# A change to a kernel

A Trainium2 kernel in Tile. Each change is traced through the code before it is run; then its result is given, and at the end why.

## The inputs

From the reference program:

~~~python
D_MODEL = 2048
BATCH = 1
SEQ = 256
DEPTH = 1
HEAD_DIM = 128
MIX_WIDTH = D_MODEL
NSA_HEADS = MIX_WIDTH // 2 // HEAD_DIM
NSA_KV_GROUPS = 2
NSA_HPG = NSA_HEADS // NSA_KV_GROUPS
MOBA_HEADS = MIX_WIDTH // 2 // HEAD_DIM
CMP_LEN = 32
CMP_STRIDE = 16
CMP_HIDDEN = HEAD_DIM
SEL_LEN = 64
SEL_TOPK = 16
WINDOW = 512
MOBA_BLOCK = 256
MOBA_TOPK = 3
D_FF = 4 * D_MODEL
ROPE_THETA = 10000.0
EPS = 1e-6
NSA_Q_CHUNK = 64
MOBA_Q_CHUNK = 16
NSA_Q_W = NSA_HEADS * HEAD_DIM
NSA_KV_W = NSA_KV_GROUPS * HEAD_DIM
NSA_GATE_W = 3 * NSA_HEADS
MOBA_W = MOBA_HEADS * HEAD_DIM
IN_WIDTHS = (NSA_Q_W,) + (NSA_KV_W,) * 6 + (NSA_GATE_W, MOBA_W, MOBA_W, MOBA_W)
IN_COLS = sum(IN_WIDTHS)
kernel_name = 'hymba_nsa_moba_sandwich_adaln_block'
_drawn_inputs = setup_inputs
def setup_inputs(seed: int = 0) -> dict:
    key = jax.random.key(seed)
    ks = jax.random.split(key, 18)
    nrm = lambda k, shape, s: jax.random.normal(k, shape, jnp.float32) * s
    L = DEPTH
    return {
        'x': nrm(ks[0], (BATCH, SEQ, D_MODEL), 1.0),
        'c': nrm(ks[1], (BATCH, D_MODEL), 1.0),
        'w_ada': nrm(ks[2], (L, D_MODEL, 6 * D_MODEL), 0.5 * D_MODEL ** -0.5),
        'b_ada': nrm(ks[3], (L, 6 * D_MODEL), 0.01),
        'pre_norm_mix': 1.0 + nrm(ks[4], (L, D_MODEL), 0.05),
        'post_norm_mix': 1.0 + nrm(ks[5], (L, D_MODEL), 0.05),
        'w_in': nrm(ks[6], (L, D_MODEL, IN_COLS), D_MODEL ** -0.5),
        'cmp_k_pos': nrm(ks[7], (L, CMP_LEN, HEAD_DIM), 0.1),
        'cmp_k_w1': nrm(ks[8], (L, CMP_LEN * HEAD_DIM, CMP_HIDDEN), (CMP_LEN * HEAD_DIM) ** -0.5),
        'cmp_k_w2': nrm(ks[9], (L, CMP_HIDDEN, HEAD_DIM), CMP_HIDDEN ** -0.5),
        'cmp_v_pos': nrm(ks[10], (L, CMP_LEN, HEAD_DIM), 0.1),
        'cmp_v_w1': nrm(ks[11], (L, CMP_LEN * HEAD_DIM, CMP_HIDDEN), (CMP_LEN * HEAD_DIM) ** -0.5),
        'cmp_v_w2': nrm(ks[12], (L, CMP_HIDDEN, HEAD_DIM), CMP_HIDDEN ** -0.5),
        'w_o': nrm(ks[13], (L, MIX_WIDTH, D_MODEL), MIX_WIDTH ** -0.5),
        'pre_norm_ffn': 1.0 + nrm(ks[14], (L, D_MODEL), 0.05),
        'post_norm_ffn': 1.0 + nrm(ks[15], (L, D_MODEL), 0.05),
        'w_up': nrm(ks[16], (L, D_MODEL, D_FF), D_MODEL ** -0.5),
        'w_down': nrm(ks[17], (L, D_FF, D_MODEL), D_FF ** -0.5),
    }
def setup_inputs(seed=0):
    import zlib
    import numpy as np
    out = dict(_drawn_inputs(seed))
    spreads = {}
    factors = {'b_ada': 3.394,
     'pre_norm_mix': 4.004,
     'post_norm_mix': 3.463,
     'cmp_k_pos': 8.0,
     'cmp_v_pos': 9.184,
     'pre_norm_ffn': 3.57,
     'post_norm_ffn': 3.918}
    for name, (base, spread) in spreads.items():
        noise = np.random.default_rng([zlib.crc32(name.encode()), seed]).standard_normal(out[name].shape)
        drawn = base * np.exp(spread * noise) if base else spread * noise
        out[name] = __import__('jax').numpy.asarray(drawn.astype(out[name].dtype))
    for name, factor in factors.items():
        out[name] = (out[name] * factor).astype(out[name].dtype)
    return out
~~~

## The kernel

This version passes the check below. Parts that the changes do not touch are left out, as marked.

~~~python
from contextlib import ExitStack
import numpy as np
import concourse.bacc as _bacc
import concourse.bass as bass
import concourse.tile as tile
from concourse import mybir
from concourse._compat import with_exitstack
from concourse.bass_utils import run_bass_kernel_spmd as _run
from concourse.masks import make_identity
F32 = mybir.dt.float32
F32R = mybir.dt.float32r
BF16 = mybir.dt.bfloat16
AF = mybir.ActivationFunctionType
ALU = mybir.AluOpType
AX = mybir.AxisListType
P = 128
T = 256
NT = T // P
D = 2048
KD = D // P
FF = 4 * D
KF = FF // P
HD = 128
NH = 8
NG = 2
HPG = NH // NG
EPS = 1e-6
NEG = -1e30
CLEN = 32
CSTR = 16
NCMP = 16
QSCALE = HD ** -0.5
ROPE_THETA = 10000.0
KC0 = NH * HD
KW0 = KC0 + 4 * NG * HD
GW = 3 * NH
WIDE = 2 * NG * HD + GW
MB0 = KW0 + WIDE
IN_COLS = MB0 + 3 * NH * HD
M_MODS = (2, 4, 4, 4, 2)
M_PLAIN = 2
M_DIRECT = (3, 7, 11)
F_MODS = (4, 4, 4, 4)
F_GROUPS = ((0, 4), (4, 8), (8, 12), (12, 16))
F_FIRST = 1
F_AT = (0, 1, 2)
GATE_K = 54
DOWN_SPARE = (61, 63)
MM_BANKS = 5
RAWBUFS = 5
WBUFS = 5
AHEAD = 4
class Unit:
    def __init__(self, load=None, prep=None, main=None, w=0, free=None):
        self.load, self.prep, self.main, self.w, self.free = load, prep, main, w, free
        self.rel = w
class Stream:
    def __init__(self):
        self.units = []
        self.side = []
        self.rate = 1
    def add(self, units):
        self.units.extend(units)
    def step(self, n=None):
        n = self.rate if n is None else n
        while self.side and n:
            try:
                next(self.side[0])
                n -= 1
            except StopIteration:
                self.side.pop(0)
    def drain(self):
        while self.side:
            self.step(1)
    def attend(self, gen, rate):
        self.side.append(gen)
        self.rate = rate
    def run(self):
        us = self.units
        nl = npr = raws = held = 0
        for j, u in enumerate(us):
            while True:
                moved = False
                while nl < len(us) and (us[nl].load is None or raws < RAWBUFS):
                    if us[nl].load is not None:
                        us[nl].load()
                        raws += 1
                    nl += 1
                    moved = True
                if npr < nl and npr <= j + AHEAD and held + us[npr].w <= WBUFS:
                    v = us[npr]
                    if v.prep is not None:
                        v.prep()
                    held += v.w
                    if v.free == "prep":
                        raws -= 1
                    npr += 1
                    moved = True
                if not moved:
                    break
            assert npr > j
            if u.main is not None:
                u.main()
            held -= u.rel
            raws -= u.free == "main"
def spread(base, extra, first, last):
    out = list(base[:first])
    n = len(extra)
    at = [first + (i * (last - first)) // max(n, 1) for i in range(n)]
    i = 0
    for j in range(first, len(base) + 1):
        while i < n and at[i] <= j:
            out.extend(extra[i])
            i += 1
        if j < len(base):
            out.append(base[j])
    while i < n:
        out.extend(extra[i])
        i += 1
    return out
@with_exitstack
def tile_adaln_block(ctx: ExitStack, tc: tile.TileContext, x, c, w_ada, b_ada, g_pm, g_qm, w_in,
                     ck_pos, ck_w1, ck_w2, cv_pos, cv_w1, cv_w2, w_o, g_pf, g_qf, w_up, w_down,
                     rope, out):
    nc = tc.nc
    x, w_ada, w_in, w_o, w_up, w_down, out = (a[0] for a in (x, w_ada, w_in, w_o, w_up, w_down, out))
    cp = ctx.enter_context(tc.tile_pool(name="cp", bufs=1))
    accp = ctx.enter_context(tc.tile_pool(name="accp", bufs=16))
    stp = ctx.enter_context(tc.tile_pool(name="stp", bufs=16))
    wp = ctx.enter_context(tc.tile_pool(name="wp", bufs=WBUFS))
    gp = ctx.enter_context(tc.tile_pool(name="gp", bufs=1))
    sm = ctx.enter_context(tc.tile_pool(name="sm", bufs=2))
    psp = ctx.enter_context(tc.tile_pool(name="psp", bufs=1, space=bass.MemoryType.PSUM))
    def chunk(name):
        return accp.tile([P, NT, 512], F32, tag="acc", name=name)
    def bank(name):
        return psp.tile([P, 512], F32, tag="sd", bufs=8 - MM_BANKS, name=name)
    def mbank(name):
        return psp.tile([P, 512], F32, tag="mm", bufs=MM_BANKS, name=name)
    def pair(name, dt=F32):
        return stp.tile([P, 2, T], dt, tag="st", name=name)
    def rawtile(name):
        return wp.tile([P, 2048], F32, tag="raw", bufs=RAWBUFS, name=name)
    def sigmoid_parts(dst, src):
        nc.vector.tensor_scalar(dst, src, -87.0, None, ALU.max)
        nc.scalar.activation(dst, dst, AF.Exp, scale=-1.0)
        nc.vector.tensor_scalar(dst, dst, 1.0, None, ALU.add)
    ident = cp.tile([P, P], F32, name="ident")
    make_identity(nc, ident)
    mhalf = cp.tile([P, 1], F32, name="mhalf")
    nc.gpsimd.memset(mhalf, -0.5)
    one = cp.tile([P, 1], F32, name="one")
    nc.gpsimd.memset(one, 1.0)
    cola = cp.tile([P, P], F32, name="cola")
    colb = cp.tile([P, 64], F32, name="colb")
    csil = cp.tile([P, KD], F32, name="csil")
    stagea = accp.tile([P, P], F32, tag="acc", name="stagea")
    stageb = accp.tile([64, P], F32, tag="acc", name="stageb")
    stagec = accp.tile([16, P], F32, tag="acc", name="stagec")
    nc.scalar.dma_start(stagec, c.rearrange("b (r p) -> (b r) p", p=P))
    nc.scalar.dma_start(stagea[0:96, :], b_ada.rearrange("b (r p) -> (b r) p", p=P))
    nc.scalar.dma_start(stagea[96:112, :], g_pm.rearrange("b (r p) -> (b r) p", p=P))
    nc.scalar.dma_start(stagea[112:128, :], g_pf.rearrange("b (r p) -> (b r) p", p=P))
    with tc.high_priority():
        pc = bank("pconst0")
        nc.tensor.transpose(pc[:, 0:16], stagec, ident[0:16, 0:16])
        sigmoid_parts(csil, pc[:, 0:KD])
        nc.vector.reciprocal(csil, csil)
        nc.vector.tensor_mul(csil, csil, pc[:, 0:KD])
    def columns():
        pa = bank("pconst2")
        nc.tensor.transpose(pa[:, 0:P], stagea, ident)
        nc.vector.tensor_copy(cola, pa[:, 0:P])
        for i in (1, 4):
            scale = cola[:, i * KD:(i + 1) * KD]
            nc.vector.tensor_scalar(scale, scale, 1.0, None, ALU.add)
    onesr = cp.tile([P, P], F32R, name="onesr")
    identb = cp.tile([P, P], BF16, name="identb")
    sel4 = cp.tile([P, 32], F32, name="sel4")
    mask = cp.tile([P, NT, NCMP + T], BF16, name="mask")
    rp = cp.tile([P, NT, 2, HD], F32, name="rp")
    w2 = cp.tile([P, 2, HD], F32, name="w2")
    def mask_constants():
        maskf = accp.tile([P, NT, NCMP + T], F32, tag="acc", name="maskf")
        nc.gpsimd.memset(maskf, 0.0)
        for t in range(NT):
            nc.gpsimd.affine_select(
                out=maskf[:, t, 0:NCMP], in_=maskf[:, t, 0:NCMP], compare_op=ALU.is_ge, fill=NEG,
                base=t * P - (CLEN - 1), pattern=[[-CSTR, NCMP]], channel_multiplier=1)
            nc.gpsimd.affine_select(
                out=maskf[:, t, NCMP:], in_=maskf[:, t, NCMP:], compare_op=ALU.is_ge, fill=NEG,
                base=t * P, pattern=[[-1, T]], channel_multiplier=1)
        nc.scalar.copy(mask, maskf)
    def late_constants():
        nc.sync.dma_start(rp, rope)
        nc.sync.dma_start(w2[:, 0, :], ck_w2[0])
        nc.sync.dma_start(w2[:, 1, :], cv_w2[0])
        nc.sync.dma_start(stageb[0:32, :], ck_pos[0])
        nc.sync.dma_start(stageb[32:64, :], cv_pos[0])
        nc.scalar.activation(onesr, ident, AF.Identity, bias=1.0, scale=0.0)
        nc.scalar.copy(identb, ident)
        mask_constants()
        nc.vector.tensor_add(sel4, ident[:, 0:32], ident[:, 32:64])
        nc.vector.tensor_add(sel4, sel4, ident[:, 64:96])
        nc.vector.tensor_add(sel4, sel4, ident[:, 96:128])
        pb = bank("pconst")
        nc.tensor.transpose(pb[:, 0:64], stageb, ident[0:64, 0:64])
        nc.scalar.copy(colb, pb[:, 0:64])
    posk, posv = colb[:, 0:32], colb[:, 32:64]
    stream = Stream()
    def rstd_of(name, parts):
        r = sm.tile([P, 1], F32, tag="rstd", bufs=4, name=name)
        if parts.shape[1] > 1:
            nc.vector.tensor_reduce(r, parts, axis=AX.X, op=ALU.add)
            src = r
        else:
            src = parts
        nc.vector.tensor_scalar(r, src, 1.0 / D, EPS, ALU.mult, ALU.add)
        nc.gpsimd.tensor_tensor(r, r, mhalf, ALU.pow)
        return r
    def transposed(name, src, xt, t):
        for q in range(4):
            b = bank(f"{name}_{q}")
            for i in range(4):
                k = 4 * q + i
                nc.tensor.transpose(b[:, i * P:(i + 1) * P], src(k), ident)
            for j in range(2):
                nc.scalar.copy(xt[2 * q + j][:, :, t * P:(t + 1) * P],
                               b[:, j * 256:(j + 1) * 256].rearrange("p (k q) -> p k q", k=2))
    def gemv_units(name, c0, width, both, krows, acc, first, direct=None):
        units = []
        nj = 2 if both else 1
        for i in range(KD // krows):
            st = {}
            def load(i=i, st=st):
                st["raw"] = rawtile(f"{name}{i}")
                src = w_ada[i * krows * P:(i + 1) * krows * P, c0:c0 + nj * D].rearrange(
                    "(k p) (j c) -> p k j c", p=P, j=nj)[:, :, :, 0:width]
                v = st["raw"][:, 0:krows * nj * width].rearrange(
                    "p (k j c) -> p k j c", k=krows, j=nj)
                for kk in range(krows):
                    nc.sync.dma_start(v[:, kk], src[:, kk])
            def prep(i=i, st=st):
                n = nj * width
                if i == 0:
                    first()
                for kk in range(krows):
                    k = i * krows + kk
                    w = st["raw"][:, kk * n:(kk + 1) * n]
                    if direct is not None and k in M_DIRECT:
                        direct(k, w)
                        continue
                    if k == 0 and not acc.seeded:
                        nc.vector.tensor_scalar(acc.t, w, csil[:, 0:1], None, ALU.mult)
                        continue
                    step = n // (2 if acc.seeded else 1)
                    for j in range(0, n, step):
                        part = acc.t[:, j:j + step]
                        nc.vector.scalar_tensor_tensor(part, w[:, j:j + step], csil[:, k:k + 1],
                                                       part, ALU.mult, ALU.add)
            units.append(Unit(load, prep, None, free="prep"))
        return units
    class Acc:
        def __init__(self, seeded):
            self.seeded, self.t = seeded, None
    def mod_units(tag, k0, nk, xt, stat):
        name = f"mod{tag}{k0}"
        acc = Acc(False)
        base = 0 if tag == "m" else 3 * D
        b0, g0 = (0, 6 * KD) if tag == "m" else (3 * KD, 7 * KD)
        gcol = cola[:, g0:g0 + KD]
        bias = cola[:, b0:b0 + 2 * KD].rearrange("p (s k) -> p s k", s=2)
        W = nk * P
        def first():
            if tag == "f" and k0 == 0:
                acc.t = chunk(name).rearrange("p a b -> p (a b)")[:, 0:2 * W]
            else:
                acc.t = gp.tile([P, 2 * W], F32, tag="ga", name=name)
        ks = slice(k0, k0 + nk)
        sums = {}
        def column_sums(w, v, stop):
            if "b" not in sums:
                sums["b"] = bank(f"{name}t")
                nc.tensor.matmul(sums["b"][:, 0:2 * nk].rearrange("p (s k) -> p s k", s=2), ident,
                                 bias[:, :, ks], start=True, stop=False, skip_group_check=True)
            for i in range(2 * nk):
                nc.tensor.matmul(sums["b"][:, i:i + 1], w[:, i * P:(i + 1) * P], v,
                                 start=False, stop=stop, skip_group_check=True)
        def direct(k, w):
            column_sums(w, csil[:, k:k + 1], False)
        units = gemv_units(name, base + k0 * P, W, True, min(1024 // W, 4), acc, first,
                           direct if tag == "m" and k0 == 0 else None)
        def reduce():
            red = sm.tile([P, 2 * nk], F32, tag="red", bufs=3, name=f"{name}red")
            if tag == "f" or k0:
                with tc.high_priority():
                    for i0 in range(0, 2 * nk, 4):
                        n = min(4, 2 * nk - i0)
                        b = bank(f"{name}t{i0}")
                        for i in range(n):
                            nc.tensor.transpose(b[:, i * P:(i + 1) * P],
                                                acc.t[:, (i0 + i) * P:(i0 + i + 1) * P], ident)
                        nc.vector.tensor_reduce(red[:, i0:i0 + n],
                                                b[:, 0:n * P].rearrange("p (k q) -> p k q", k=n),
                                                axis=AX.X, op=ALU.add)
                    nc.vector.tensor_add(red.rearrange("p (s k) -> p s k", s=2),
                                         red.rearrange("p (s k) -> p s k", s=2), bias[:, :, ks])
                    nc.vector.tensor_mul(red[:, nk:], red[:, nk:], gcol[:, ks])
                return lambda k: (red[:, k - k0:k - k0 + 1], red[:, nk + k - k0:nk + k - k0 + 1])
            with tc.high_priority():
                column_sums(acc.t, one, True)
                b = sums["b"]
                nc.vector.tensor_mul(red[:, nk:], b[:, nk:2 * nk], gcol[:, ks])
                nc.vector.tensor_copy(red[:, 0:nk], b[:, 0:nk])
            return lambda k: (red[:, k - k0:k - k0 + 1], red[:, nk + k - k0:nk + k - k0 + 1])
        def main():
            of = reduce()
            with tc.high_priority():
                for k in range(k0, k0 + nk):
                    xv = xt[k // 2]
                    if tag == "m" and k0 == 0 and k % 2:
                        shift, scale = of(k)
                        nc.vector.tensor_scalar(xv[:, k % 2, :], xv[:, k % 2, :], scale, shift,
                                                ALU.mult, ALU.add)
                    else:
                        modulate(xv[:, k % 2, :], xv[:, k % 2, :], *of(k))
                    if k % 2 and not (tag == "m" and k < M_PLAIN):
                        stat[k // 2] = (pair(f"{name}hi{k}", F32R), pair(f"{name}lo{k}", F32R))
                        split2(xv, *stat[k // 2])
        last = Unit(None, None, main)
        last.reduce = reduce
        units.append(last)
        return [[u] for u in units]
    def modulate(dst, src, shift, scale):
        nc.scalar.activation(dst, src, AF.Identity, bias=shift, scale=scale)
    def split2(src, hi, lo):
        nc.scalar.copy(hi, src)
        nc.vector.tensor_sub(lo, src, hi.bitcast(F32))
    def gate_units(tag, gpost, hold, whole=True):
        name = f"gate{tag}"
        acc = Acc(True)
        base = 2 * D if tag == "m" else 5 * D
        def first():
            acc.t = gp.tile([P, D], F32, tag="ga", name=name)
            nc.gpsimd.memset(acc.t, 0.0)
            nc.sync.dma_start(acc.t[0:1, :], b_ada[:, base:base + D])
        units = gemv_units(name, base, D, False, 1, acc, first)
        st = {}
        def load():
            st["raw"] = rawtile(f"{name}post")
            nc.sync.dma_start(st["raw"], gpost.partition_broadcast(P))
        def part(q):
            b = bank(f"{name}b{q}")
            qs = slice(q * 512, (q + 1) * 512)
            hi, lo = (pair(f"{name}{n}{q}", F32R).rearrange("p a b -> p (a b)") for n in ("hi", "lo"))
            split2(acc.t[:, qs], hi, lo)
            nc.tensor.matmul(b, onesr, hi, start=True, stop=False)
            nc.tensor.matmul(b, onesr, lo, start=False, stop=True)
            nc.vector.tensor_mul(acc.t[:, qs], b, st["raw"][:, qs])
            hold["G"] = acc.t
        def main():
            for q in range(4):
                part(q)
        hold["part"] = part
        if whole:
            units.append(Unit(load, None, main, free="main"))
        else:
            units.append(Unit(load))
        return [[u] for u in units]
    def weight_units(name, wap, ks, col0, parts, stat, ps_of, done, spare=(), plain=0):
        ncol = parts[-1][0] + parts[-1][1]
        units = []
        for i0 in range(0, len(ks), 2):
            st = {}
            def load(i0=i0, st=st):
                st["raw"] = rawtile(f"{name}_{ks[i0]}")
                k = ks[i0]
                nc.sync.dma_start(
                    st["raw"][:, 0:2 * ncol].rearrange("p (k c) -> p k c", k=2),
                    wap[k * P:(k + 2) * P, col0:col0 + ncol].rearrange("(k p) c -> p k c", p=P))
            for kk in range(2):
                def prep(st=st, kk=kk, i0=i0):
                    hi, lo = split(st["raw"][:, kk * ncol:(kk + 1) * ncol], f"{name}_{ks[i0] + kk}",
                                   i0 + kk in spare)
                    st[kk] = (hi, lo)
                def half(t, st=st, kk=kk, i=i0 + kk):
                    k, first, last = ks[i], i == 0, i == len(ks) - 1
                    if k < plain:
                        raw, s32 = st["raw"], stat(k, t)
# ... lines 390 to 392 left out
                    for ci, (off, wd) in enumerate(parts):
                        b = ps_of(ci, t, first)
                        cs = slice(off, off + wd)
                        if k < plain:
                            nc.tensor.matmul(b[:, 0:wd], s32,
                                             raw[:, kk * ncol + off:kk * ncol + off + wd],
                                             start=first, stop=last)
# ... lines 400 to 404 left out
                def main(half=half):
                    for t in range(NT):
                        half(t)
# ... lines 408 to 416 left out
        def main():
            for t in range(NT):
                if t and parts > 1:
                    for n in range(parts):
                        for h in halves:
                            h(t, (n,))
                else:
                    for h in halves:
                        h(t)
                if between is not None:
                    between(t)
# ... lines 428 to 430 left out
    def split(src, name, spare=False):
        n = src.shape[1]
        pool, tags = (accp, ("acc", "acc")) if spare else (wp, ("whi", "wlo"))
        hi = pool.tile([P, 1024], F32R, tag=tags[0], name=f"{name}hi")
        lo = pool.tile([P, 1024], F32R, tag=tags[1], name=f"{name}lo")
        nc.scalar.copy(hi[:, 0:n], src)
        nc.vector.tensor_sub(lo[:, 0:n], src, hi[:, 0:n].bitcast(F32))
        return hi, lo
    def products(o, shi, slo, whi, wlo, first, last):
        nc.tensor.matmul(o, shi, whi, start=first, stop=False)
        nc.tensor.matmul(o, shi, wlo, start=False, stop=False)
        nc.tensor.matmul(o, slo, whi, start=False, stop=last)
    def banks(name):
        ps = {}
        def of(ci, t, first):
            if first:
                ps[ci, t] = mbank(f"{name}_{ci}_{t}")
            return ps[ci, t]
        return of
    xnm = []
    def x_units(t):
        st = {}
        def load():
            st["x"] = [chunk(f"x{t}{h}").rearrange("p a b -> p (a b)") for h in range(2)]
            with tc.high_priority():
                for h, v in enumerate(st["x"]):
                    nc.sync.dma_start(v, x[t * P:(t + 1) * P, h * 1024:(h + 1) * 1024])
        def prep():
            junk = gp.tile([P, D], F32, tag="ga", name=f"xj{t}")
            ss = sm.tile([P, 2], F32, tag="ss", name=f"xss{t}")
            for h, v in enumerate(st["x"]):
                nc.scalar.activation(junk[:, h * 1024:(h + 1) * 1024], v, AF.Square,
                                     accum_out=ss[:, h:h + 1])
            with tc.high_priority():
                r = rstd_of(f"xr{t}", ss)
                for v in st["x"]:
                    nc.vector.tensor_scalar(v, v, r, None, ALU.mult)
        def main():
            if t == 0:
                xnm.extend(pair(f"xnm{i}") for i in range(KD // 2))
            transposed(f"xt{t}", lambda k: st["x"][k // 8][:, (k % 8) * P:(k % 8 + 1) * P], xnm, t)
        u = Unit(None, prep, main)
        u.begin = load
        return u
    hstat = {}
    def hs(k, t):
        if k < M_PLAIN:
            return xnm[k // 2][:, k % 2, t * P:(t + 1) * P]
        hi, lo = hstat[k // 2]
        return hi[:, k % 2, t * P:(t + 1) * P], lo[:, k % 2, t * P:(t + 1) * P]
    mixctx = ctx.enter_context(ExitStack())
    mixp = mixctx.enter_context(tc.tile_pool(name="mixp", bufs=1))
    wide = mixp.tile([P, NT, WIDE], F32, name="wide")
# ... lines 484 to 510 left out
    kt = mixp.tile([P, NG, NCMP + 2 * T], F32, name="kt")
    vcn = mixp.tile([NCMP, NG, HD], F32, name="vcn")
    gates = mixp.tile([P, NT, GW], F32, name="gates")
    scmp = mixp.tile([P, HPG, NT, NCMP], F32, name="scmp")
    ot = {}
    def roped(dst, src, nh, t):
        tmp = accp.tile([P, 4, HD], F32, tag="acc", name="rtmp")
        cs = rp[:, t, 0, :].unsqueeze(1).to_broadcast([P, nh, HD])
        nc.vector.tensor_mul(dst, src, cs)
        h2 = HD // 2
        sw = tmp[:, 0:nh, :]
        for a in range(2):
            sn = rp[:, t, 1, a * h2:(a + 1) * h2].unsqueeze(1).to_broadcast([P, nh, h2])
            nc.vector.tensor_mul(sw[:, :, a * h2:(a + 1) * h2],
                                 src[:, :, (1 - a) * h2:(2 - a) * h2], sn)
        nc.vector.tensor_add(dst, dst, sw)
    def head_transposes(name, src, dst, scale=None):
        for hp in range(2):
            b = bank(f"{name}{hp}")
            for i in range(2):
                for t in range(NT):
                    nc.tensor.transpose(b[:, (2 * i + t) * P:(2 * i + t + 1) * P],
                                        src[:, t, (2 * hp + i) * HD:(2 * hp + i + 1) * HD], ident)
            o = dst[:, 2 * hp:2 * hp + 2, :].rearrange("p h q -> p (h q)")
            if scale is None:
                nc.scalar.copy(o, b)
            else:
                nc.scalar.mul(o, b, scale)
    def four(ap):
        return ap.rearrange("p (h d) -> p h d", d=HD)
    def rope4(name, src):
        dst = chunk(name)
        for t in range(NT):
            roped(four(dst[:, t, :]), four(src[:, t, :]), 4, t)
        return dst
    xl = {}
    def cmp_inputs():
# ... lines 548 to 550 left out
        for which, src, off, pos in (("k", kr, 0, posk), ("v", acc["kcv"], NG * HD, posv)):
            ext = accp.tile([P, NG, T + CSTR], F32, tag="acc", name=f"cext{which}")
# ... lines 553 to 560 left out
            xs = accp.tile([P, CLEN, NG, NCMP], F32, tag="acc", name=f"xl{which}")
# ... lines 562 to 569 left out
    def cmp_units(which, w1):
        units = []
        for half in range(2):
            st = {}
            def load(half=half, st=st):
                st["raw"] = rawtile(f"w1{which}{half}")
                nc.sync.dma_start(
                    st["raw"].rearrange("p (l h) -> p l h", h=HD),
                    w1[half * 2048:(half + 1) * 2048, :].rearrange("(l p) h -> p l h", p=P))
            def main(half=half, st=st):
                if half == 0:
                    cps[which] = bank(f"cps{which}")
                b = cps[which]
                for i in range(16):
                    l = half * 16 + i
                    j = l % 4
                    nc.tensor.matmul(b[32 * j:32 * j + 32, 0:HD],
                                     xl[which][:, l, :, :].rearrange("p g c -> p (g c)"),
                                     st["raw"][:, i * HD:(i + 1) * HD],
                                     start=l < 4, stop=l >= CLEN - 4, skip_group_check=True)
                if half == 1:
                    cmp_finish(which)
            units.append(Unit(load, None, main, free="main"))
        return units
    def cmp_finish(which):
        part = mixp.tile([P, HD], F32, tag="cpart", bufs=1, name=f"cpart{which}")
# ... lines 596 to 598 left out
        sh = mixp.tile([P, 32], F32, tag="csh", bufs=1, name=f"csh{which}")
# ... lines 600 to 628 left out
    def scores(b, t, o, q, keyt, lo, n, msk):
        nc.tensor.matmul(b[:, o:o + n], q, keyt, start=True, stop=False)
        nc.tensor.matmul(b[:, o + lo:o + n], identb, msk, start=False, stop=True)
    def softmax(b, spans, e, es, sums):
        nm = mixp.tile([P, 2], F32, tag="nm", bufs=4, name="nm")
        for i, (o, n) in enumerate(spans):
            nc.vector.tensor_reduce(nm[:, i:i + 1], b[:, o:o + n], axis=AX.X, op=ALU.max,
                                    negate=True)
        for i, (o, n) in enumerate(spans):
            nc.scalar.activation(e[:, es[i]:es[i] + n], b[:, o:o + n], AF.Exp,
                                 bias=nm[:, i:i + 1], accum_out=sums[:, i:i + 1])
    def pt_transposes(name, e, dst):
        b = bank(name)
        for i in range(3):
            nc.tensor.transpose(b[:, i * P:(i + 1) * P],
                                e[:, (0, 128, 256)[i]:(128, 256, 384)[i]], ident)
        nc.scalar.copy(dst, b[:, 0:384])
    def out_split(b, h):
        if h % 2 == 0:
            ot[h // 2] = (pair(f"othi{h}", F32R), pair(f"otlo{h}", F32R))
        hi, lo = ot[h // 2]
        nc.scalar.copy(hi[:, h % 2, :], b[:, 0:T])
        nc.vector.tensor_sub(lo[:, h % 2, :], b[:, 0:T], hi[:, h % 2, :].bitcast(F32))
    def pv(b, vs, pt, first, last):
        nc.tensor.matmul(b[:, 0:T], vs[0], pt[:, 0:T], start=first, stop=False)
        nc.tensor.matmul(b[:, P:T], vs[1], pt[:, T:T + P], start=False, stop=last)
    def nsa():
        qt, ee, pts, ss = {}, {}, {}, {}
        def q_part(g):
            r = rope4(f"qr{g}", acc[f"qn{g}"])
            yield
            qt[g] = accp.tile([P, HPG, T], F32, tag="acc", name=f"qt{g}")
            head_transposes(f"qt{g}", r, qt[g], QSCALE)
            yield
        def s_part(h):
            g, i = divmod(h, HPG)
            q = [qt[g][:, i, t * P:(t + 1) * P] for t in range(NT)]
            e = mixp.tile([P, 2, 384], F32, tag="ee", bufs=2, name=f"ee{h}")
            sums = mixp.tile([P, 2, NT], F32, tag="sums", bufs=3, name=f"sums{h}")
# ... lines 668 to 681 left out
        def t_part(h):
# ... lines 683 to 690 left out
            pt = accp.tile([P, 2, 384], F32, tag="acc", name=f"pt{h}")
# ... lines 692 to 696 left out
        def c_part(g):
            s8 = scmp.rearrange("p h t c -> p (h t) c")
            m = mixp.tile([P, HPG * NT], F32, tag="cm", bufs=1, name=f"cm{g}")
            w = mixp.tile([P, HPG, NT], F32, tag="cw", bufs=1, name=f"cw{g}")
# ... lines 701 to 712 left out
            pc = accp.tile([NCMP, HPG, T], F32, tag="acc", name=f"pc{g}")
# ... lines 714 to 723 left out
        def o_part(h):
            g, i = divmod(h, HPG)
            b = bank(f"on{h}")
            pt = pts.pop(h)
            vs = [acc["ksv"][:, t, (NG + g) * HD:(NG + g + 1) * HD] for t in range(NT)]
            vw = [wide[:, t, (NG + g) * HD:(NG + g + 1) * HD] for t in range(NT)]
            pv(b, vs, pt[:, 0, :], True, False)
            pv(b, vw, pt[:, 1, :], False, False)
            nc.tensor.matmul(b[:, 0:T], vcn[:, g, :], pts["c", g][:, i, :], start=False, stop=True)
            out_split(b, h)
            yield
# ... lines 735 to 748 left out
    def moba():
        qt, km, ee, pts, ss = {}, {}, {}, {}, {}
        def qk_part(g):
            r = rope4(f"mq{g}", acc[f"qm{g}"])
            yield
            qt[g] = accp.tile([P, HPG, T], F32, tag="acc", name=f"mqt{g}")
            head_transposes(f"mqt{g}", r, qt[g], QSCALE)
            yield
            r = rope4(f"mk{g}", acc[f"km{g}"])
            yield
            km[g] = accp.tile([P, HPG, T], F32, tag="acc", name=f"mkt{g}")
            head_transposes(f"mkt{g}", r, km[g])
            yield
        def s_part(h):
            g, i = divmod(h, HPG)
            e = mixp.tile([P, 384], F32, tag="ee", bufs=2, name=f"me{h}")
            sums = mixp.tile([P, NT], F32, tag="sums", bufs=3, name=f"ms{h}")
            b = bank(f"sm{h}")
            scores(b, 0, 0, qt[g][:, i, 0:P], km[g][:, i, 0:P], 0, P, mask[:, 0, NCMP:NCMP + P])
            scores(b, 1, P, qt[g][:, i, P:T], km[g][:, i, :], P, T, mask[:, 0, NCMP:NCMP + P])
            softmax(b, [(0, P), (P, T)], e, (0, P), sums)
            ee[h], ss[h] = e, sums
            yield
        def t_part(h):
            e, sums = ee.pop(h), ss.pop(h)
            nc.vector.reciprocal(sums, sums)
            for t in range(NT):
                es = slice(t * P, (t + 1) * P + t * P)
                nc.scalar.mul(e[:, es], e[:, es], sums[:, t:t + 1])
            pt = accp.tile([P, 384], F32, tag="acc", name=f"mp{h}")
            pt_transposes(f"mpt{h}", e, pt)
            pts[h] = pt
            yield
        def o_part(h):
            g, i = divmod(h, HPG)
            b = bank(f"om{h}")
            pv(b, [acc[f"vm{g}"][:, t, i * HD:(i + 1) * HD] for t in range(NT)], pts.pop(h),
               True, True)
            out_split(b, NH + h)
            yield
        yield from qk_part(0)
        for h in range(NH):
            yield from s_part(h)
            if h >= 1:
                yield from t_part(h - 1)
            if h == 1:
                yield from qk_part(1)
            if h >= 2:
                yield from o_part(h - 2)
        yield from t_part(NH - 1)
        yield from o_part(NH - 2)
        yield from o_part(NH - 1)
    gate_m, gate_f = {}, {}
    k0s = np.cumsum((0,) + M_MODS).tolist()
    mods = [mod_units("m", k0, n, xnm, hstat) for k0, n in zip(k0s, M_MODS)]
    xu = [x_units(0), x_units(1)]
    columns()
    gm = gate_units("m", g_qm, gate_m)
    def call(f):
        return [Unit(None, None, f)]
    def in_units(name, k0, k1):
        c0, parts, dsts = blocks[name]
        return weight_units(f"in_{name}{k0}", w_in, list(range(k0, k1)), c0, parts, hs,
                            banks(f"in_{name}{k0}"), in_done(name, dsts, parts), plain=M_PLAIN)
    def flat(lists):
        return [u for b in lists for u in b]
    turn0 = in_units("qm", 0, 6)
    turn1 = in_units("kv", 2, 10)
    turn2 = in_units("qm", 6, 14)
    m0 = flat(mods[0])
    load0 = m0[0].load
    def load_first():
        load0()
        for u in xu:
            u.begin()
    m0[0].load = load_first
    stream.add(xu + m0)
    base = flat(in_units(n, 0, 2) for n in ("kv", "kw", "qn", "vm", "km")) + turn0[:2]
    stream.add(spread(base, mods[1], 1, len(base) - 1))
    base = turn0[2:] + flat(in_units(n, 2, 6) for n in ("km", "vm", "qn", "kw")) + turn1[:4]
    base.insert(3, Unit(None, late_constants))
    stream.add(spread(base, mods[2], 0, len(base) - 3))
    base = turn1[4:] + flat(in_units(n, 6, 10) for n in ("kw", "qn", "vm", "km")) + turn2[:4]
    stream.add(spread(base, mods[3], 0, len(base) - 3))
    base = turn2[4:]
    per = [in_units(n, 10, 16) for n in ("kv", "kw", "qn")]
    stream.add(spread(base, mods[4], 0, len(base) - 1))
    w1 = cmp_units("k", ck_w1[0]) + cmp_units("v", cv_w1[0])
    base = per[0] + per[1] + call(cmp_inputs) + call(keys)
    base += spread(per[2], [[u] for u in w1], 2, len(per[2]))
    base += (call(lambda: stream.attend(nsa(), 2)) + in_units("qm", 14, 16)
             + in_units("km", 10, 16) + in_units("vm", 10, 16))
    stream.add(spread(base, gm[:3], len(base) - 8, len(base)))
    def os_(k, t):
        hi, lo = ot[k // 2]
        return hi[:, k % 2, t * P:(t + 1) * P], lo[:, k % 2, t * P:(t + 1) * P]
    oacc = {}
    osq = [sm.tile([P, 4], F32, name=f"osq{t}", bufs=1) for t in range(NT)]
    def o_done(half, grp):
        def done(ci, t, b):
            n = half * 2 + ci
            if n not in oacc:
                oacc[n] = chunk(f"oacc{n}")
            dst = oacc[n][:, t, :]
            if grp == 0:
                nc.scalar.copy(dst, b)
            else:
                nc.vector.tensor_add(dst, b, dst)
                nc.scalar.activation(b, dst, AF.Square, accum_out=osq[t][:, n:n + 1])
                nc.vector.tensor_mul(dst, dst, gate_m["G"][:, n * 512:(n + 1) * 512])
        return done
    def o_units(grp):
        ks = list(range(grp * NH, (grp + 1) * NH))
        res = []
        for half in range(2):
            name = f"wo{grp}{half}"
            res += weight_units(name, w_o, ks, half * 1024, C2, os_, banks(name),
                                o_done(half, grp),
                                (1, 3, 5) if half and grp else ())
        return res
    xs = {}
    def xagain(t):
        def load():
            xs[t] = rawtile(f"xa{t}")
            nc.sync.dma_start(xs[t], x[t * P:(t + 1) * P, :])
        return Unit(load, None, None)
    xnf, fstat = [], {}
    k0s = np.cumsum((0,) + F_MODS).tolist()
    ffn_mods = [mod_units("f", k0, n, xnf, fstat) for k0, n in zip(k0s, F_MODS)]
    def fs(k, t):
        hi, lo = fstat[k // 2]
        return hi[:, k % 2, t * P:(t + 1) * P], lo[:, k % 2, t * P:(t + 1) * P]
    x2h = {"mod": {}}
    def keep_mod(k0, n, last):
        def main():
            f = last.reduce()
            x2h["mod"].update((k, f(k)) for k in range(k0, k0 + n))
        return [Unit(None, None, main)]
    first_mods = [g for k0, n, m in zip(k0s, F_MODS, ffn_mods[:F_FIRST])
                  for g in m[:-1] + [keep_mod(k0, n, m[-1][0])]]
    def open_x2():
        mixctx.close()
        x2p = ctx.enter_context(tc.tile_pool(name="x2p", bufs=1))
        x2h["x"] = x2p.tile([P, NT, D], F32, name="x2")
    def after_mixer(t):
        x2 = x2h["x"]
        n0 = F_GROUPS[0][1]
        if t == 0:
            x2h["t"] = [chunk(f"xm{i}") for i in range(-(-n0 // 4))]
            xnf.extend(None if 2 * i < n0 else pair(f"xnf{i}") for i in range(KD // 2))
            for i in range(n0 // 2):
                fstat[i] = (pair(f"xmhi{i}", F32R), pair(f"xmlo{i}", F32R))
        with tc.high_priority():
            r = rstd_of(f"or{t}", osq[t])
            ss = sm.tile([P, 4], F32, tag="ss4", name=f"x2ss{t}")
            for n in range(4):
                cs = slice(n * 512, (n + 1) * 512)
                nc.vector.scalar_tensor_tensor(x2[:, t, cs], oacc[n][:, t, :], r, xs[t][:, cs],
                                               ALU.mult, ALU.add)
                nc.scalar.activation(xs[t][:, cs], x2[:, t, cs], AF.Square,
                                     accum_out=ss[:, n:n + 1])
# ... lines 910 to 943 left out
    NB = FF // 1024
    facc = {}
    later = []
    def squares(n):
        f = facc[n]
        bs = []
        for j in range(2):
            b = bank(f"ft{n}{j}")
            for i in range(2):
                for t in range(NT):
                    nc.tensor.transpose(b[:, (2 * i + t) * P:(2 * i + t + 1) * P],
                                        f[:, t, (2 * j + i) * P:(2 * j + i + 1) * P], ident)
            bs.append(b)
        fv = f.rearrange("p a b -> p (a b)")
        for j in range(2):
            nc.scalar.activation(fv[:, j * 512:(j + 1) * 512], bs[j], AF.Square)
    def up_done(blk, g):
        def done(ci, t, b):
            n = blk * 2 + ci
            if n not in facc:
                facc[n] = chunk(f"facc{n}")
            dst = facc[n][:, t, :]
            if g == 0:
                nc.scalar.copy(dst, b)
            else:
                nc.vector.tensor_add(dst, b, dst)
            if g == len(F_GROUPS) - 1:
                nc.scalar.activation(dst, dst, AF.Relu)
                if t == NT - 1:
                    later.append(n)
        return done
    def later_unit():
        if later:
            squares(later.pop(0))
    gf = gate_units("f", g_qf, gate_f, False)
    for g, span in enumerate(F_GROUPS):
        ks = list(range(*span))
        lastg = g == len(F_GROUPS) - 1
        base = []
        for blk in range(NB):
            name = f"up{g}_{blk}"
            spare = ((1,), (1, 3))[blk] if g == 0 and blk < 2 else ()
            us = weight_units(name, w_up, ks, blk * 1024, C2, fs, banks(name), up_done(blk, g),
                              spare)
            if lastg and blk:
                us = us[:2] + call(later_unit) + us[2:4] + call(later_unit) + us[4:]
            base += us
        extra = [u for i, m in enumerate(ffn_mods) for u in m
                 if i >= F_FIRST and g == F_AT[i - F_FIRST]]
        if g == 0:
            token_major(base[:8])
        start = 8 if g == 0 else 2
        at = len(base) - 6
        stream.add(spread(base[:at], extra[:-1], start, at) + flat(extra[-1:])
                   + base[at:])
    fst, dps = {}, {}
    def fsplit(q):
        hi, lo = pair(f"fhi{q}", F32R), pair(f"flo{q}", F32R)
        f = facc[q // 2].rearrange("p a b -> p (a b)").rearrange("p (k q) -> p k q", k=4)
        f = f[:, 2 * (q % 2):2 * (q % 2) + 2, :]
        nc.scalar.copy(hi, f)
        nc.vector.tensor_sub(lo, f, hi.bitcast(F32))
        fst[q] = (hi, lo)
    fsq = [sm.tile([P, 4], F32, name=f"fsq{t}", bufs=1) for t in range(NT)]
    fg = {}
    def ends(k, n, t):
        q = k - GATE_K
        cut = n == t == 0
        return k == 0 or cut and 0 <= q < 4, k == KF - 1 or cut and 0 <= q + 1 < 4
    def part_done(q):
        if q == 0:
            fg[0] = chunk("fg0")
            nc.scalar.copy(fg[0][:, 0, :], dps[0, 0])
        else:
            nc.vector.tensor_add(fg[0][:, 0, :], dps[0, 0], fg[0][:, 0, :])
    def down_done(n, t, b):
        if n not in fg:
            fg[n] = chunk(f"fg{n}")
        if n == t == 0:
            b = fg[0][:, 0, :]
            nc.vector.tensor_add(b, dps[0, 0], b)
        junk = pair("junk").rearrange("p a b -> p (a b)")
        nc.scalar.activation(junk, b, AF.Square, accum_out=fsq[t][:, n:n + 1])
        nc.vector.tensor_mul(fg[n][:, t, :], b, gate_f["G"][:, n * 512:(n + 1) * 512])
    def finish(t):
        x2 = x2h["x"]
        with tc.high_priority():
            r = rstd_of(f"fr{t}", fsq[t])
        for n in range(4):
            cs = slice(n * 512, (n + 1) * 512)
            nc.vector.scalar_tensor_tensor(x2[:, t, cs], fg[n][:, t, :], r, x2[:, t, cs],
                                           ALU.mult, ALU.add)
            if t:
                nc.sync.dma_start(out[t * P:(t + 1) * P, cs], x2[:, t, cs])
        if t == 0:
            nc.sync.dma_start(out[0:P, :], x2[:, 0, :])
    def down_units(k):
        st = {}
        def load():
            st["raw"] = rawtile(f"dn{k}")
            nc.sync.dma_start(st["raw"], w_down[k * P:(k + 1) * P, :])
        def prep():
            if k % 2 == 0:
                fsplit(k // 2)
            st["w"] = [split(st["raw"][:, i * 1024:(i + 1) * 1024], f"dn{k}{i}",
                             k in DOWN_SPARE) for i in range(2)]
        def main():
            if k == 0:
                for t in range(NT):
                    for n in range(4):
                        own = (n, t) in ((0, 0), (3, 1), (2, 1))
                        dps[n, t] = (bank if own else mbank)(f"dps{n}{t}")
            q = k - GATE_K
            if 0 <= q < 4:
                half(1)
                gate_f["part"](q)
                dps[0, 0] = bank(f"dps00_{q}")
                half(0, (1, 2, 3, 0))
            else:
                half(0)
            if 0 <= q + 1 < 4:
                part_done(q + 1)
            if not 0 <= q < 4:
                half(1)
        def half(t, order=(0, 1, 2, 3)):
            hi, lo = fst[k // 2]
            ts_ = slice(t * P, (t + 1) * P)
            for n in order:
                whi, wlo = st["w"][n // 2]
                cs = slice((n % 2) * 512, (n % 2 + 1) * 512)
                products(dps[n, t], hi[:, k % 2, ts_], lo[:, k % 2, ts_], whi[:, cs],
                         wlo[:, cs], *ends(k, n, t))
                if k == KF - 1:
                    down_done(n, t, dps[n, t])
        u = Unit(load, prep, main, w=0 if k in DOWN_SPARE else 2, free="prep")
        u.half = half
        return u
    dn = [down_units(k) for k in range(KF)]
    token_major(dn[-4:], finish, 4)
    stream.add(2 * call(later_unit)
               + spread(dn[:GATE_K], gf, 4, GATE_K - 2) + dn[GATE_K:GATE_K + 4]
               + [Unit(free="main")] + dn[GATE_K + 4:])
    stream.run()
def kernel(**inputs):
    pos = np.arange(T, dtype=np.float32)
# ... lines 1089 to 1092 left out
    tab = tab.reshape(NT, P, 2, HD).transpose(1, 0, 2, 3).astype(np.float32)
    names = ["x", "c", "w_ada", "b_ada", "pre_norm_mix", "post_norm_mix", "w_in", "cmp_k_pos",
             "cmp_k_w1", "cmp_k_w2", "cmp_v_pos", "cmp_v_w1", "cmp_v_w2", "w_o", "pre_norm_ffn",
             "post_norm_ffn", "w_up", "w_down"]
    nc = _bacc.Bacc("TRN2", target_bir_lowering=False, num_devices=1)
    arrays, args = {}, []
    for n in names + ["rope"]:
        a = np.ascontiguousarray(tab if n == "rope" else inputs[n])
        arrays[f"in_{n}_dram"] = a
        args.append(nc.dram_tensor(f"in_{n}_dram", a.shape, mybir.dt.from_np(a.dtype),
                                   kind="ExternalInput").ap())
    args.append(nc.dram_tensor("out_0_dram", (1, T, D), F32, kind="ExternalOutput").ap())
# ... lines 1105 to 1109 left out
~~~

## The check

Each version is built for the chip and then run in the instruction-level simulator with its race detector on. The run must end, and the outputs must be finite and agree with the reference within bounds. A version can fail by a data race, a semaphore race, a deadlock, NaN or inf, wrong values, a read of memory that it has not written, or a refusal by the build. The simulator fills memory that was never written with NaN and refuses most reads of bytes that still belong to an earlier tile. Tile gives a tile its slot at its first write; tiles of one tag take their slots in the order in which the code first writes them, while other ready work may be reordered; a deadlock over slots is found when the kernel is built.

## Change 1, to the kernel above

~~~diff
--- before.py
+++ after.py
@@ -37,7 +37,7 @@
 WIDE = 2 * NG * HD + GW
 MB0 = KW0 + WIDE
 IN_COLS = MB0 + 3 * NH * HD
-M_MODS = (2, 4, 4, 4, 2)
+M_MODS = (1, 1, 4, 4, 4, 2)
 M_PLAIN = 2
 M_DIRECT = (3, 7, 11)
 F_MODS = (4, 4, 4, 4)
@@ -158,15 +158,17 @@
     stageb = accp.tile([64, P], F32, tag="acc", name="stageb")
     stagec = accp.tile([16, P], F32, tag="acc", name="stagec")
     nc.scalar.dma_start(stagec, c.rearrange("b (r p) -> (b r) p", p=P))
-    nc.scalar.dma_start(stagea[0:96, :], b_ada.rearrange("b (r p) -> (b r) p", p=P))
-    nc.scalar.dma_start(stagea[96:112, :], g_pm.rearrange("b (r p) -> (b r) p", p=P))
-    nc.scalar.dma_start(stagea[112:128, :], g_pf.rearrange("b (r p) -> (b r) p", p=P))
     with tc.high_priority():
         pc = bank("pconst0")
         nc.tensor.transpose(pc[:, 0:16], stagec, ident[0:16, 0:16])
-        sigmoid_parts(csil, pc[:, 0:KD])
-        nc.vector.reciprocal(csil, csil)
-        nc.vector.tensor_mul(csil, csil, pc[:, 0:KD])
+        sig = gp.tile([P, KD], F32, tag="ga", name="csig")
+        sigmoid_parts(sig, pc[:, 0:KD])
+        nc.vector.reciprocal(sig, sig)
+        nc.vector.tensor_mul(csil, sig, pc[:, 0:KD])
+    def load_columns():
+        nc.scalar.dma_start(stagea[0:96, :], b_ada.rearrange("b (r p) -> (b r) p", p=P))
+        nc.scalar.dma_start(stagea[96:112, :], g_pm.rearrange("b (r p) -> (b r) p", p=P))
+        nc.scalar.dma_start(stagea[112:128, :], g_pf.rearrange("b (r p) -> (b r) p", p=P))
     def columns():
         pa = bank("pconst2")
         nc.tensor.transpose(pa[:, 0:P], stagea, ident)
@@ -271,28 +273,28 @@
         gcol = cola[:, g0:g0 + KD]
         bias = cola[:, b0:b0 + 2 * KD].rearrange("p (s k) -> p s k", s=2)
         W = nk * P
+        early = tag == "m" and k0 < M_PLAIN
         def first():
-            if tag == "f" and k0 == 0:
+            if early or tag == "f" and k0 == 0:
                 acc.t = chunk(name).rearrange("p a b -> p (a b)")[:, 0:2 * W]
             else:
                 acc.t = gp.tile([P, 2 * W], F32, tag="ga", name=name)
         ks = slice(k0, k0 + nk)
         sums = {}
         def column_sums(w, v, stop):
-            if "b" not in sums:
+            fresh = "b" not in sums
+            if fresh:
                 sums["b"] = bank(f"{name}t")
-                nc.tensor.matmul(sums["b"][:, 0:2 * nk].rearrange("p (s k) -> p s k", s=2), ident,
-                                 bias[:, :, ks], start=True, stop=False, skip_group_check=True)
             for i in range(2 * nk):
                 nc.tensor.matmul(sums["b"][:, i:i + 1], w[:, i * P:(i + 1) * P], v,
-                                 start=False, stop=stop, skip_group_check=True)
+                                 start=fresh, stop=stop, skip_group_check=True)
         def direct(k, w):
             column_sums(w, csil[:, k:k + 1], False)
         units = gemv_units(name, base + k0 * P, W, True, min(1024 // W, 4), acc, first,
                            direct if tag == "m" and k0 == 0 else None)
         def reduce():
             red = sm.tile([P, 2 * nk], F32, tag="red", bufs=3, name=f"{name}red")
-            if tag == "f" or k0:
+            if not early:
                 with tc.high_priority():
                     for i0 in range(0, 2 * nk, 4):
                         n = min(4, 2 * nk - i0)
@@ -310,20 +312,18 @@
             with tc.high_priority():
                 column_sums(acc.t, one, True)
                 b = sums["b"]
-                nc.vector.tensor_mul(red[:, nk:], b[:, nk:2 * nk], gcol[:, ks])
-                nc.vector.tensor_copy(red[:, 0:nk], b[:, 0:nk])
+                for i in range(2):
+                    nc.vector.scalar_tensor_tensor(
+                        red[:, i * nk:(i + 1) * nk], b[:, i * nk:(i + 1) * nk],
+                        cola[:, b0 + i * KD + k0:b0 + i * KD + k0 + 1],
+                        gcol[:, ks] if i else one, ALU.add, ALU.mult)
             return lambda k: (red[:, k - k0:k - k0 + 1], red[:, nk + k - k0:nk + k - k0 + 1])
         def main():
             of = reduce()
             with tc.high_priority():
                 for k in range(k0, k0 + nk):
                     xv = xt[k // 2]
-                    if tag == "m" and k0 == 0 and k % 2:
-                        shift, scale = of(k)
-                        nc.vector.tensor_scalar(xv[:, k % 2, :], xv[:, k % 2, :], scale, shift,
-                                                ALU.mult, ALU.add)
-                    else:
-                        modulate(xv[:, k % 2, :], xv[:, k % 2, :], *of(k))
+                    modulate(xv[:, k % 2, :], xv[:, k % 2, :], *of(k))
                     if k % 2 and not (tag == "m" and k < M_PLAIN):
                         stat[k // 2] = (pair(f"{name}hi{k}", F32R), pair(f"{name}lo{k}", F32R))
                         split2(xv, *stat[k // 2])
@@ -802,7 +802,6 @@
     k0s = np.cumsum((0,) + M_MODS).tolist()
     mods = [mod_units("m", k0, n, xnm, hstat) for k0, n in zip(k0s, M_MODS)]
     xu = [x_units(0), x_units(1)]
-    columns()
     gm = gate_units("m", g_qm, gate_m)
     def call(f):
         return [Unit(None, None, f)]
@@ -819,20 +818,23 @@
     load0 = m0[0].load
     def load_first():
         load0()
+        load_columns()
         for u in xu:
             u.begin()
     m0[0].load = load_first
-    stream.add(xu + m0)
-    base = flat(in_units(n, 0, 2) for n in ("kv", "kw", "qn", "vm", "km")) + turn0[:2]
-    stream.add(spread(base, mods[1], 1, len(base) - 1))
+    stream.add(xu + m0[:2] + [Unit(None, columns)] + m0[2:])
+    kv = in_units("kv", 0, 2)
+    stream.add(kv[:1] + flat(mods[1]) + kv[1:])
+    base = flat(in_units(n, 0, 2) for n in ("kw", "qn", "vm", "km")) + turn0[:2]
+    stream.add(spread(base, mods[2], 1, len(base) - 1))
     base = turn0[2:] + flat(in_units(n, 2, 6) for n in ("km", "vm", "qn", "kw")) + turn1[:4]
     base.insert(3, Unit(None, late_constants))
-    stream.add(spread(base, mods[2], 0, len(base) - 3))
+    stream.add(spread(base, mods[3], 0, len(base) - 3))
     base = turn1[4:] + flat(in_units(n, 6, 10) for n in ("kw", "qn", "vm", "km")) + turn2[:4]
-    stream.add(spread(base, mods[3], 0, len(base) - 3))
+    stream.add(spread(base, mods[4], 0, len(base) - 3))
     base = turn2[4:]
     per = [in_units(n, 10, 16) for n in ("kv", "kw", "qn")]
-    stream.add(spread(base, mods[4], 0, len(base) - 1))
+    stream.add(spread(base, mods[5], 0, len(base) - 1))
     w1 = cmp_units("k", ck_w1[0]) + cmp_units("v", cv_w1[0])
     base = per[0] + per[1] + call(cmp_inputs) + call(keys)
     base += spread(per[2], [[u] for u in w1], 2, len(per[2]))
@@ -1024,11 +1026,22 @@
             nc.vector.tensor_add(b, dps[0, 0], b)
         junk = pair("junk").rearrange("p a b -> p (a b)")
         nc.scalar.activation(junk, b, AF.Square, accum_out=fsq[t][:, n:n + 1])
+        if n >= 2:
+            with tc.high_priority():
+                final_rstd(n, t)
         nc.vector.tensor_mul(fg[n][:, t, :], b, gate_f["G"][:, n * 512:(n + 1) * 512])
+    frstd = [[sm.tile([P, 1], F32, name=f"fr{t}{i}", bufs=1) for i in range(2)] for t in range(NT)]
+    def final_rstd(n, t):
+        s, r = frstd[t]
+        if n == 2:
+            nc.vector.tensor_reduce(s, fsq[t][:, 0:3], axis=AX.X, op=ALU.add)
+            nc.vector.tensor_scalar(s, s, 1.0 / D, EPS, ALU.mult, ALU.add)
+        else:
+            nc.vector.tensor_scalar(r, fsq[t][:, 3:4], 1.0 / D, s, ALU.mult, ALU.add)
+            nc.gpsimd.tensor_tensor(r, r, mhalf, ALU.pow)
     def finish(t):
         x2 = x2h["x"]
-        with tc.high_priority():
-            r = rstd_of(f"fr{t}", fsq[t])
+        r = frstd[t][1]
         for n in range(4):
             cs = slice(n * 512, (n + 1) * 512)
             nc.vector.scalar_tensor_tensor(x2[:, t, cs], fg[n][:, t, :], r, x2[:, t, cs],
~~~

### Trace

1. The hunks, in order.
   - `M_MODS` becomes six groups, with k0 = 0, 1, 2, 6, 10, 14.
   - The `stagea` loads move into `load_columns`. The sigmoid works in `sig` (tag `ga`, 1 slot) and `csil` is written last.
   - `early` marks k0 = 0 and 1. Their accumulators become `acc` chunks of 2*W = 256 columns.
   - `column_sums` drops the bias matmul and uses `start=fresh` for each column.
   - `reduce` takes the column path for both early groups and adds the bias on VectorE.
   - `main` always calls `modulate`.
   - `columns` becomes a prep unit, and the stream order is rebuilt around `kv`.
   - `final_rstd` splits the last reduction over n == 2 and n == 3, using `frstd`.

2. Is `csil` still right? `sig` = 1 + exp(-max(c, -87)), then its reciprocal, then `tensor_mul(csil, sig, pc[:, 0:KD])`. That gives silu(c), with one PSUM tensor input, which VectorE allows. `sig` is first written before `xj0`, the next `ga` tile, and its last read depends only on `pc` and `sig` itself. The one slot can therefore pass on.

3. Is `stagea` written before `columns` reads it? In `run`, j = 0 has xu[0] and xu[1] with `load` None, so the load loop reaches us[2], whose load is `load_first`. That runs `load0()`, `load_columns()` and both `begin` calls. Preps follow, up to index 4: xu0, xu1, m0[0], m0[1], columns. All 128 rows (0:96, 96:112, 112:128) are filled first. Outside `columns`, `cola` is first read in `reduce` of m0's last unit, after that prep. The views `bias` and `gcol` taken earlier are only slices.

4. Group k0 = 1. W = 128 and krows = min(8, 4) = 4, so there are 4 load units and one last unit. `direct` is None for it. `column_sums(acc.t, one, True)` is the first and only call: i = 0 writes column 0 with start, i = 1 writes column 1 with start. The second start clears the bits but not the data, and nothing accumulates afterwards, so both columns hold full sums. This group is correct.

5. Group k0 = 0, where `direct` is used. `M_DIRECT` = (3, 7, 11), nk = 1, so `range(2 * nk)` is i = 0, 1. The prep of unit 0 covers k = 0..3: k = 0 seeds `acc.t`, k = 1 and 2 add to it, and k = 3 calls `column_sums(w, csil[:, 3:4], False)`. Does `start=fresh` hold for both columns of one bank?
   - `fresh` is computed once, before the loop, and stays True for i = 0 and i = 1.
   - k = 3, i = 0: start clears the bank, writes column 0 and sets its bit.
   - k = 3, i = 1: start clears the whole 2 KiB bank again, column 0's bit included, writes column 1 and sets only column 1's bit.
   - k = 7, i = 0: `start=False` and column 0's bit is clear, so this product overwrites the k = 3 partial sum and sets the bit.
   - k = 7, i = 1: the bit is set, so it adds.
   - k = 11 and the final `column_sums(acc.t, one, True)` add in both columns.
   The Trainium skill, in PSUM — Partial Sum Buffer, states that `first_mm` clears the bits over the whole bank and written quadrants, and that a second open group's start makes the first group's next matmul overwrite, with no error raised. M is 128 here, so all four quadrants are affected. `skip_group_check=True` silences a check of the groups.

6. What column 0 is. The raw layout is `p (k j c)` with j = 2, so w[:, 0:128] is the shift half and w[:, 128:256] the scale half. Column 0 is thus the shift for channels 0..127, missing rows 384..511 of `w_ada`. The removed block was exactly the single start that wrote all 2*nk columns at once and left every bit set.

7. Size of the loss. `w_ada` has a spread of 0.5/sqrt(2048) = 0.011, and silu(c) has an rms of about 0.6. Over 128 rows the missing term is about sqrt(128) * 0.011 * 0.6 = 0.075, against a full shift of about 0.3. It enters `xnm[0]` for every token. Through `w_in` it moves each projection by about sqrt(128) * 0.075 / 45 = 0.019, where projections are about 4. Logits of spread near 16 then move by roughly 0.07, and attention weights by several percent. That is far above the rounding error which the hi/lo products of this kernel work to suppress. The values stay finite.

8. The fused bias. For nk = 1, `scalar_tensor_tensor(red[:, i:i+1], b[:, i:i+1], cola[...], gcol or one, ADD, MULT)` gives (b + bias) * 1 for the shift. For the scale it gives (b + bias + 1) * g, since `columns` adds 1 to columns KD..2*KD of `cola`. The indices b0 + i*KD + k0 match. There is one PSUM input; the others are in SBUF from partition 0. This place is sound.

9. Stream and slots. `kv[:1]` handles k = 0, for which `xnm[0][:, 0]` is already modulated; `kv[1:]` comes after mods[1], which modulates k = 1. The kv raw tile plus four mods[1] raws makes 5, which fits `RAWBUFS`, and the mods raws free at prep. In tag `sd`, `pconst0`, the mod0 bank and `pconst2` fill 3 slots; the first and third free by independent reads, so `xt0_*` can proceed. The insides of `weight_units` and `in_done` are left out, so their release of raws is not judged.

10. `final_rstd`. At n = 2, s = (f0 + f1 + f2)/D + EPS. At n = 3, r = f3/D + s, then the power of -0.5. Immediate plus [P, 1] pointer scalars are legal, and `fsq` columns are written by the preceding Square. `frstd` exists before `stream.run()`. `token_major` is left out, but the printed `half` in `down_units` visits n = 0..3 in order at k = 63. The same-engine read-after-write is ordered by Tile's semaphores. The algebra closes.

11. Weighing. The clearing in step 5 follows from TensorE program order and occurs on every schedule. No race, unwritten read, slot cycle or illegal operand was found on the printed lines. The forecast is finite but wrong values from the lost k = 3 term of the first shift column; the remaining doubt is how loose the bounds are.

Verdict before the run: it gives wrong values (chance of passing: 10 in 100).

### Result

The version passed the check.

## Why change 1 passed

A near version read memory that it had not written, or went out of bounds:

~~~text
RuntimeError: Attempt to read data for sbuf tensor cola_85 (id: 9) accessed memory that's uninitialized
~~~

From that version to this one:

~~~diff
--- before.py
+++ after.py
@@ -167,7 +167,7 @@
         nc.vector.tensor_mul(csil, sig, pc[:, 0:KD])
     def load_columns():
-        nc.sync.dma_start(stagea[0:96, :], b_ada.rearrange("b (r p) -> (b r) p", p=P))
-        nc.sync.dma_start(stagea[96:112, :], g_pm.rearrange("b (r p) -> (b r) p", p=P))
-        nc.sync.dma_start(stagea[112:128, :], g_pf.rearrange("b (r p) -> (b r) p", p=P))
+        nc.scalar.dma_start(stagea[0:96, :], b_ada.rearrange("b (r p) -> (b r) p", p=P))
+        nc.scalar.dma_start(stagea[96:112, :], g_pm.rearrange("b (r p) -> (b r) p", p=P))
+        nc.scalar.dma_start(stagea[112:128, :], g_pf.rearrange("b (r p) -> (b r) p", p=P))
     def columns():
         pa = bank("pconst2")
@@ -283,11 +283,10 @@
         sums = {}
         def column_sums(w, v, stop):
-            if "b" not in sums:
+            fresh = "b" not in sums
+            if fresh:
                 sums["b"] = bank(f"{name}t")
-                nc.tensor.matmul(sums["b"][:, 0:2 * nk].rearrange("p (s k) -> p s k", s=2), ident,
-                                 bias[:, :, ks], start=True, stop=False, skip_group_check=True)
             for i in range(2 * nk):
                 nc.tensor.matmul(sums["b"][:, i:i + 1], w[:, i * P:(i + 1) * P], v,
-                                 start=False, stop=stop, skip_group_check=True)
+                                 start=fresh, stop=stop, skip_group_check=True)
         def direct(k, w):
             column_sums(w, csil[:, k:k + 1], False)
@@ -314,6 +313,9 @@
                 column_sums(acc.t, one, True)
                 b = sums["b"]
-                nc.vector.tensor_mul(red[:, nk:], b[:, nk:2 * nk], gcol[:, ks])
-                nc.vector.tensor_copy(red[:, 0:nk], b[:, 0:nk])
+                for i in range(2):
+                    nc.vector.scalar_tensor_tensor(
+                        red[:, i * nk:(i + 1) * nk], b[:, i * nk:(i + 1) * nk],
+                        cola[:, b0 + i * KD + k0:b0 + i * KD + k0 + 1],
+                        gcol[:, ks] if i else one, ALU.add, ALU.mult)
             return lambda k: (red[:, k - k0:k - k0 + 1], red[:, nk + k - k0:nk + k - k0 + 1])
         def main():
@@ -817,12 +819,8 @@
     def load_first():
         load0()
+        load_columns()
         for u in xu:
             u.begin()
     m0[0].load = load_first
-    load1 = m0[1].load
-    def load_second():
-        load1()
-        load_columns()
-    m0[1].load = load_second
     stream.add(xu + m0[:2] + [Unit(None, columns)] + m0[2:])
     kv = in_units("kv", 0, 2)
~~~

The easiest place to break is the order of `cola`'s write and its first read. The units run `xu + m0[:2] + [Unit(None, columns)] + m0[2:]`, so preps go xu0, xu1, m0[0], m0[1], `columns`. The prep of m0[0] covers k = 0 to 3 and calls `direct` at k = 3.

In the near version `column_sums` opened its bank there with a matmul reading `bias[:, :, ks]`, a view of `cola`, two preps before `columns()` was traced. The message names `cola`. Here that matmul is gone. The bias enters through `scalar_tensor_tensor(... cola[...] ..., ALU.add, ALU.mult)` in `reduce`, at the main of m0's last unit (index 7), after `columns` (index 4). The rule comes from the code and the message: a read traced before the write finds unwritten bytes. In the passing kernel above, `columns()` ran before the stream.

One risk stays open. By the PSUM skill page, `start=fresh` on column 1 clears column 0's bit, so k = 7 overwrites the k = 3 shift term. The pass does not show that the bounds absorb the loss; this is merely likely. On the chip (not run) the page predicts a shift for channels 0 to 127 that lacks its k = 3 term, by step 7 about 0.075 against a full shift of about 0.3.

The trace in hindsight. Step 5 applied the skill page correctly to `start=fresh`, but the forecast took the lost term as nearly sure to fail this check, at 10 in 100 for a pass. Step 7 carried the weight: "attention weights by several percent", called far above rounding error, which is not the check's bound; no bound is printed.

Its own numbers give 0.019 on projections of about 4, roughly 0.5 percent. The lost term is one vector shared by all tokens, so without RoPE its key-side part would, outside the compressed branch, add the same amount to every logit of a query and cancel in the softmax; this kernel does apply RoPE, and the query-side part does not cancel, so this alone does not bound the error. Printed constants also rule out selection flips: `SEL_TOPK` 16 blocks of `SEL_LEN` 64 exceed 256 tokens, and `MOBA_BLOCK` is 256. That made a pass plausible without settling it.

Step 3 did find the place that the near version broke, with the right prep order, but did not link it to the removed bias matmul. Step 6 credited that matmul only with opening the bits.

To carry over. When a constant's preparation moves into a streamed unit, list every prep traced before it and check that none reads the constant. When several columns of one PSUM bank each open with start, count the lost partial sum by the skill page, and compare its size with the check's bound before calling the version failing.
